# Decayed-score recurrence of the gated linear-attention mixer, reworked to process heads two at a time

A Trainium2 kernel in Tile, reviewed for correctness before it was run.

## The reference

~~~python
import math
import jax, jax.numpy as jnp
from jax import lax
import numpy as np
D_MODEL = 1024
BATCH = 1
SEQ = 512
DEPTH = 2
HG_HEADS = 4
HG_DK = 128
HG_DV = 128
HG_WIDTH = HG_HEADS * HG_DK
HG_CHUNK = 64
AT_HEADS = 8
AT_KV_HEADS = 2
AT_HEAD_DIM = 64
AT_WIDTH = AT_HEADS * AT_HEAD_DIM
AT_KV_WIDTH = AT_KV_HEADS * AT_HEAD_DIM
WINDOW = 128
ATT_BLOCK = 128
N_BRANCH = 2
D_FF = 2816
N_NORMS = 6
EPS = 1e-6
IN_SIZES = (HG_WIDTH, HG_WIDTH, HG_WIDTH, HG_WIDTH,
            AT_WIDTH, AT_KV_WIDTH, AT_KV_WIDTH, D_MODEL, D_MODEL)
D_IN = sum(IN_SIZES)
IN_SPLITS = tuple(int(v) for v in np.cumsum(IN_SIZES)[:-1])
kernel_name = "hybrid_hgrn2_swa_sink_macaron"
def rms_norm(x, gain):
    xf = x.astype(jnp.float32)
    y = xf * lax.rsqrt(jnp.mean(xf * xf, axis=-1, keepdims=True) + EPS)
    return (y * gain.astype(jnp.float32)).astype(x.dtype)
def swiglu(h, w_gate, w_up, w_down):
    return (jax.nn.silu(h @ w_gate) * (h @ w_up)) @ w_down
def alibi_slopes(n_heads):
    idx = jnp.arange(1, n_heads + 1, dtype=jnp.float32)
    return jnp.exp2(-8.0 * idx / n_heads)
def hgrn2_mixer(q, f_logit, i, g_out, lb, head_gain):
    B, S, _ = q.shape
    dt = q.dtype
    nc = S // HG_CHUNK
    lb = lb.astype(jnp.float32)
    z = f_logit.astype(jnp.float32)
    log_f = jnp.logaddexp(jnp.log(lb), jnp.log1p(-lb) + jax.nn.log_sigmoid(z))
    k = (1.0 - lb) * jax.nn.sigmoid(-z)
    qf = jax.nn.silu(q.astype(jnp.float32))
    vf = i.astype(jnp.float32)
    def to_chunks(t, d):
        return t.reshape(B, nc, HG_CHUNK, HG_HEADS, d).transpose(1, 0, 3, 2, 4)
    qc, kc, vc, gc = (to_chunks(qf, HG_DK), to_chunks(k, HG_DK),
                      to_chunks(vf, HG_DV), to_chunks(log_f, HG_DK))
    causal = jnp.tril(jnp.ones((HG_CHUNK, HG_CHUNK), dtype=bool))
    def step(state, inp):
        qb, kb, vb, gb = inp
        G = jnp.cumsum(gb, axis=2)
        o_inter = jnp.einsum('bhtd,bhde->bhte', qb * jnp.exp(G), state)
        diff = G[:, :, :, None, :] - G[:, :, None, :, :]
        decay = jnp.exp(jnp.where(causal[:, :, None], diff, -jnp.inf))
        scores = jnp.einsum('bhtd,bhtsd,bhsd->bhts', qb, decay, kb)
        o = o_inter + jnp.einsum('bhts,bhse->bhte', scores, vb)
        G_last = G[:, :, -1:, :]
        new_state = (jnp.exp(G_last[:, :, 0, :])[..., None] * state
                     + jnp.einsum('bhsd,bhse->bhde', kb * jnp.exp(G_last - G), vb))
        return new_state, o
    state0 = jnp.zeros((B, HG_HEADS, HG_DK, HG_DV), jnp.float32)
    _, o = lax.scan(step, state0, (qc, kc, vc, gc))
    o = o.transpose(1, 0, 3, 2, 4).reshape(B, S, HG_HEADS, HG_DV)
    o = o * lax.rsqrt(jnp.mean(o * o, axis=-1, keepdims=True) + EPS) * head_gain.astype(jnp.float32)
    o = o.reshape(B, S, HG_WIDTH) * jax.nn.silu(g_out.astype(jnp.float32))
    return o.astype(dt)
def swa_sink_attention(q, k, v, sinks):
    B, S, _ = q.shape
    dt = q.dtype
    L = ATT_BLOCK
    nb = S // L
    G = AT_HEADS // AT_KV_HEADS
    qb = q.reshape(B, nb, L, AT_KV_HEADS, G, AT_HEAD_DIM)
    kb = k.reshape(B, nb, L, AT_KV_HEADS, AT_HEAD_DIM)
    vb = v.reshape(B, nb, L, AT_KV_HEADS, AT_HEAD_DIM)
    pad = ((0, 0), (1, 0), (0, 0), (0, 0), (0, 0))
    kk = jnp.concatenate([jnp.pad(kb[:, :-1], pad), kb], axis=2)
    vv = jnp.concatenate([jnp.pad(vb[:, :-1], pad), vb], axis=2)
    s = jnp.einsum('bnqhgd,bnkhd->bnhgqk', qb, kk).astype(jnp.float32) * (AT_HEAD_DIM ** -0.5)
    qi = jnp.arange(L)[:, None] + L
    kj = jnp.arange(2 * L)[None, :]
    dist = qi - kj
    in_window = (dist >= 0) & (dist < WINDOW)
    key_exists = (jnp.arange(nb)[:, None] * L + kj - L) >= 0
    mask = in_window[None] & key_exists[:, None, :]
    slopes = alibi_slopes(AT_HEADS).reshape(AT_KV_HEADS, G)
    s = s - slopes[:, :, None, None] * dist.astype(jnp.float32)
    s = jnp.where(mask[None, :, None, None], s, -jnp.inf)
    sink = jnp.broadcast_to(sinks.astype(jnp.float32).reshape(AT_KV_HEADS, G)[None, None, :, :, None, None],
                            s.shape[:-1] + (1,))
    p = jax.nn.softmax(jnp.concatenate([s, sink], axis=-1), axis=-1)[..., :-1]
    out = jnp.einsum('bnhgqk,bnkhd->bnqhgd', p.astype(dt), vv)
    return out.reshape(B, S, AT_WIDTH)
def setup_inputs(seed: int = 0) -> dict:
    key = jax.random.key(seed)
    ks = jax.random.split(key, 16)
    f32 = jnp.float32
    def w(k, shape, fan_in):
        return jax.random.normal(k, shape, f32) * (fan_in ** -0.5)
    return {
        "x": jax.random.normal(ks[0], (BATCH, SEQ, D_MODEL), f32),
        "norm_gains": 1.0 + 0.1 * jax.random.normal(ks[1], (DEPTH, N_NORMS, D_MODEL), f32),
        "w_ffn1_gate": w(ks[2], (DEPTH, D_MODEL, D_FF), D_MODEL),
        "w_ffn1_up": w(ks[3], (DEPTH, D_MODEL, D_FF), D_MODEL),
        "w_ffn1_down": w(ks[4], (DEPTH, D_FF, D_MODEL), D_FF),
        "w_in": w(ks[5], (DEPTH, D_MODEL, D_IN), D_MODEL),
        "hgrn_lower_bounds": jax.random.normal(ks[6], (DEPTH, HG_WIDTH), f32),
        "hgrn_head_gain": 1.0 + 0.1 * jax.random.normal(ks[7], (DEPTH, HG_DV), f32),
        "attn_sinks": 0.5 * jax.random.normal(ks[8], (DEPTH, AT_HEADS), f32),
        "w_branch_hgrn": w(ks[9], (DEPTH, HG_WIDTH, D_MODEL), HG_WIDTH),
        "w_branch_attn": w(ks[10], (DEPTH, AT_WIDTH, D_MODEL), AT_WIDTH),
        "w_out": w(ks[11], (DEPTH, D_MODEL, D_MODEL), D_MODEL),
        "w_ffn2_gate": w(ks[12], (DEPTH, D_MODEL, D_FF), D_MODEL),
        "w_ffn2_up": w(ks[13], (DEPTH, D_MODEL, D_FF), D_MODEL),
        "w_ffn2_down": w(ks[14], (DEPTH, D_FF, D_MODEL), D_FF),
    }
def reference(x, norm_gains, w_ffn1_gate, w_ffn1_up, w_ffn1_down, w_in, hgrn_lower_bounds,
              hgrn_head_gain, attn_sinks, w_branch_hgrn, w_branch_attn, w_out,
              w_ffn2_gate, w_ffn2_up, w_ffn2_down):
    lb_all = jnp.cumsum(jax.nn.softmax(hgrn_lower_bounds.astype(jnp.float32), axis=0), axis=0)
    lb_all = lb_all - lb_all[0:1]
    for l in range(DEPTH):
        gn = norm_gains[l]
        h = rms_norm(x, gn[0])
        x = x + 0.5 * rms_norm(swiglu(h, w_ffn1_gate[l], w_ffn1_up[l], w_ffn1_down[l]), gn[1])
        h = rms_norm(x, gn[2])
        proj = h @ w_in[l]
        hq, hf, hi, hg, aq, ak, av, gate_a, gate_b = jnp.split(proj, IN_SPLITS, axis=-1)
        y_hg = hgrn2_mixer(hq, hf, hi, hg, lb_all[l], hgrn_head_gain[l]) @ w_branch_hgrn[l]
        y_at = swa_sink_attention(aq, ak, av, attn_sinks[l]) @ w_branch_attn[l]
        mixed = jax.nn.sigmoid(gate_a) * y_hg + jax.nn.sigmoid(gate_b) * y_at
        x = x + rms_norm(mixed @ w_out[l], gn[3])
        h = rms_norm(x, gn[4])
        x = x + 0.5 * rms_norm(swiglu(h, w_ffn2_gate[l], w_ffn2_up[l], w_ffn2_down[l]), gn[5])
    return x
_drawn_inputs = setup_inputs
def setup_inputs(seed=0):
    import zlib
    import numpy as np
    out = dict(_drawn_inputs(seed))
    spreads = {}
    factors = {'attn_sinks': 3.018}
    for name, (base, spread) in spreads.items():
        noise = np.random.default_rng([zlib.crc32(name.encode()), seed]).standard_normal(out[name].shape)
        drawn = base * np.exp(spread * noise) if base else spread * noise
        out[name] = __import__('jax').numpy.asarray(drawn.astype(out[name].dtype))
    for name, factor in factors.items():
        out[name] = (out[name] * factor).astype(out[name].dtype)
    return out
~~~

## The kernel before

This version passed the check below.

Parts that the change does not touch are left out, as marked.

~~~python
from contextlib import ExitStack
import concourse.bass as bass
import concourse.tile as tile
from concourse import mybir
from concourse._compat import with_exitstack
F32 = mybir.dt.float32
F32R = mybir.dt.float32r
I32 = mybir.dt.int32
AF = mybir.ActivationFunctionType
ALU = mybir.AluOpType
AX = mybir.AxisListType
PSUM = bass.MemoryType.PSUM
P = 128
D = 1024
S = 512
DEPTH = 2
KT = D // P
TT = S // P
D_FF = 2816
FT = D_FF // P
H = 4
NH = 8
HD = 64
EPS = 1e-6
LEVELS = (1, 2, 4, 8, 16, 32, 64)
MASKS = [(m, n) for b in LEVELS[:-1:2] for m, n in ((b, b), (2 * b, 2 * b), (2 * b, b))] + [(64, 64)]
SLOTS = 61
WAIT = dict(
    first=0.0, spread=2300.0, squares=1700.0, lay=34500.0, laid=770.0, normed=7600.0, final=2600.0,
    head=2600.0, level=1720.0, chunks=1270.0, blocks=350.0, norm=2370.0, gate=8000.0,
    values=1200.0, scores=2000.0, exp=9000.0, shares=4500.0, turn=1900.0, turned=3000.0, rest=1200.0, lent=3500.0, apart=4000.0, block=2000.0, pair=4000.0, att0=1260.0, att1=12300.0,
)
W32, WS, AHEAD, TAIL, PLAIN, FIRST, EARLY, LATE = 4, 6, 3, 4, 4, 7, 4, 8
TURN = 0
LEAD = 8
ORDER = ("p1", "p6", "p2", "p7", "p5", "p4", "p3")
DMAS = ()
HEADS = (0, 4, 1, 5, 2, 6, 3, 7)
@with_exitstack
def trunk(ctx: ExitStack, tc: tile.TileContext, xin, wall, gains, lbT, hgain, sinks, c_dist, c_mask, c_ident, out):
    nc = tc.nc
    cp = ctx.enter_context(tc.tile_pool(name="cp", bufs=1))
    sb = ctx.enter_context(tc.tile_pool(name="sb", bufs=1))
    ps = ctx.enter_context(tc.tile_pool(name="ps", bufs=1, space=PSUM))
    dr = ctx.enter_context(tc.tile_pool(name="dr", bufs=1, space=bass.MemoryType.DRAM))
    ctx.enter_context(
        tc.manual_schedule(
            engines={mybir.EngineType.PE}
        )
    )
    seq = [0]
    def nm(s):
        seq[0] += 1
        return f"{s}_{seq[0]}"
    def big(dt=F32, shape=None):
        return sb.tile(shape or [P, S], dt, tag="s", name=nm("s"), bufs=SLOTS)
    def small(shape, tag, bufs=4, dt=F32):
        return sb.tile(shape, dt, tag=tag, name=nm(tag), bufs=bufs)
    def acc():
        return ps.tile([P, S], F32, tag="acc", name=nm("acc"), bufs=5)
    def aux():
        return ps.tile([P, S], F32, tag="aux", name=nm("aux"), bufs=3)
    def const(shape, name, dt=F32):
        return cp.tile(shape, dt, tag=name, name=name)
    class Order:
        def __init__(self):
            self.t = 0.0
            self.rest = 0.0
            self.cos = []
        def spawn(self, gen, delay=0.0):
            self.cos.append([self.t + delay, len(self.cos), gen])
        def step(self, c):
            t = self.t = max(self.t, c[0])
            try:
                wait = next(c[2])
                c[0] = self.t + wait
            except StopIteration:
                self.cos.remove(c)
            if self.t > t:
                self.rest = self.t + WAIT["rest"]
        def poll(self):
            while self.t >= self.rest:
                ready = [c for c in self.cos if c[0] <= self.t]
                if not ready:
                    break
                self.step(min(ready, key=lambda c: c[0]))
        def until(self, cond):
            self.poll()
            while not cond():
                self.step(min(self.cos, key=lambda c: c[0]))
    order = Order()
    def mm(o, lhsT, rhs, start, stop):
        nc.tensor.matmul(o, lhsT, rhs, start=start, stop=stop)
        n = 1
        for d in rhs.shape[1:]:
            n *= d
        if rhs.dtype == F32:
            order.t += max(n / 2.4, 27.0) * (2 if lhsT.shape[1] == 64 and n < 256 else 4)
        else:
            order.t += max(n / 2.4, 107.0)
    def transpose(o, src):
        nc.tensor.transpose(o, src, ident)
        order.t += 107.0
    g_sb = const([P, DEPTH, 6, KT], "g_sb")
    nc.scalar.dma_start(g_sb, gains)
    xs = [big() for _ in range(KT)]
    nc.sync.dma_start(xs[0], xin[:, 0, :])
    x_d = dr.tile([TT, 2, P, S], F32, name="x_d")
    rows_d = dr.tile([DEPTH * 6 * KT, P], F32, name="rows_d")
    ones = const([P, P], "ones")
    nc.vector.memset(ones, 1.0)
    eps_t = const([P, 1], "eps_t")
    nc.vector.memset(eps_t, EPS)
    p = aux()
    for _ in range(15):
        mm(p[:, :P], ones, ones, True, True)
    pin = tc.keep_in_program_order
    class Item:
        def __init__(self, kind, u, left=8):
            self.kind, self.u, self.left = kind, u, left
    class Stream:
        def __init__(self):
            self.n, self.wall = 0, 0
            self.items = []
# ... lines 125 to 144 left out
        def gates(self):
            u, v, h = self.n, self.wall, (slice(0, D // 2), slice(D // 2, D))
            self.src[u + 1] = [(h[0], wall[v + 1][:, h[1]]), (h[1], wall[v + 2][:, h[0]])]
            self.src[u + 2] = [(h[0], wall[v + 1][:, h[0]]), (h[1], wall[v + 2][:, h[1]])]
# ... lines 149 to 184 left out
        def load(self, upto):
            while self.dma < min(upto, self.n):
                w = sb.tile([P, D], F32, tag="w32", name=nm("w32"), bufs=W32)
# ... lines 188 to 203 left out
        def quarter(self, it):
# ... lines 205 to 208 left out
            elif it.kind == "p6":
                t = sb.tile([P, D], F32, tag="tt", name=nm("tt"), bufs=2)
# ... lines 211 to 223 left out
            it.hi = sb.tile([P, D], F32R, tag="whi", name=nm("whi"), bufs=WS)
            it.lo = sb.tile([P, D], F32R, tag="wlo", name=nm("wlo"), bufs=WS)
# ... lines 226 to 238 left out
        def split(self):
# ... lines 240 to 244 left out
            it.hi = sb.tile([P, D], F32R, tag="whi", name=nm("whi"), bufs=WS)
            it.lo = sb.tile([P, D], F32R, tag="wlo", name=nm("wlo"), bufs=WS)
# ... lines 247 to 252 left out
            if it.kind == "b":
                self.t13 = sb.tile([P, D], F32, tag="tt", name=nm("tt"), bufs=2)
# ... lines 255 to 257 left out
            elif it.kind == "c":
                t = sb.tile([P, D], F32, tag="tt", name=nm("tt"), bufs=2)
# ... lines 260 to 285 left out
        def need(self, i):
# ... lines 287 to 290 left out
            return self.items[i]
        def next(self, n=1, uses=1):
            c = self.c
            assert c + n <= 8
# ... lines 295 to 300 left out
        def whole(self):
# ... lines 302 to 304 left out
            return it
        def block(self, it, c):
            return it, 1, it.hi[:, c * P : (c + 1) * P], it.lo[:, c * P : (c + 1) * P]
        def used(self, b):
# ... lines 309 to 312 left out
    ws = Stream()
    def mm3(o, st, mv, start, stop):
        mm(o, st[0], mv[0], start, False)
        mm(o, st[0], mv[1], False, False)
        mm(o, st[1], mv[0], False, stop)
    def wmm(o, b, mv, start, stop, poll=True):
        mm3(o, b[2:], mv, start, stop)
        ws.used(b)
        if poll:
            order.poll()
    def cut(pair, c):
        return pair[0][:, c], pair[1][:, c]
    def split(src, scale=None, to=None):
        hi, lo = to or (big(F32R), big(F32R))
        if scale is None:
# ... lines 328 to 339 left out
    HALF = (slice(0, S // 2), slice(S // 2, S))
    WHOLE = slice(0, S)
    class Squares:
        def __init__(self):
            self.sum = None
        def add(self, src, c=WHOLE, first=False):
            if self.sum is None:
                self.sum = big()
            if first:
                nc.scalar.activation(out=self.sum[:, c], in_=src, func=AF.Square)
            else:
                sq = big()
                nc.scalar.activation(out=sq[:, c], in_=src, func=AF.Square)
                nc.vector.tensor_tensor(self.sum[:, c], self.sum[:, c], sq[:, c], op=ALU.add)
    def rstd(sq, box, wait):
        n = sq.shape[-1] // P
        c = aux()
# ... lines 357 to 360 left out
        with tc.high_priority(offset=int(WAIT["first"])):
# ... lines 362 to 366 left out
            )
        yield WAIT[wait]
        b = aux()
        mm(b[:, : n * P], ones, dg[:, :n, :].rearrange("p a b -> p (a b)"), True, True)
        box.append(b)
    def quarter_sums(a11, a12, a21, a22, flip=False):
# ... lines 373 to 381 left out
        return s, t
    def pair_split(v, how=split):
        return how(v, to=(big(F32R, [P, 2, S // 2]), big(F32R, [P, 2, S // 2])))
    class Quarters:
# ... lines 386 to 390 left out
    class First(Quarters):
        def __init__(self):
            self.h = []
            self.have = [0, 0]
# ... lines 395 to 442 left out
    class Pre(Quarters):
        def __init__(self, l, n):
            self.l, self.n = l, n
            self.h = []
# ... lines 447 to 459 left out
        def raw(self, half, i):
            return [cut(self.h[k + 4 * i], HALF[half]) for k in range(4)]
        def turn(self, half, get):
            c = HALF[half]
            for kp in range(KT // 2):
# ... lines 465 to 484 left out
    def squares(v, o):
        junk = big()
        pin(nc.scalar.activation(out=junk, in_=v, func=AF.Square, accum_out=o))
    def root(ss, n):
        t = small([P, 2], "rt", 8)
        nc.vector.tensor_scalar(t[:, 0:1], ss[:, 0:1], 1.0 / n, EPS, op0=ALU.mult, op1=ALU.add)
# ... lines 491 to 493 left out
    class Late(Quarters):
        def __init__(self, src, k0):
            self.src, self.k0 = src, k0
            self.x1, self.x56, self.x37, self.t = [], [], [], []
# ... lines 498 to 512 left out
    def down(src, kt, l, n, nxt, fast):
# ... lines 514 to 516 left out
        def ready(n):
            for i in range(min(n, kt)):
                if not isinstance(src[i], tuple):
                    src[i] = split(src[i])
        def halves(w, i):
            return w.rearrange("p (m two c) -> p m two c", two=2, c=P)[:, :, i, :]
        def piece(b, t, h, j, i):
# ... lines 524 to 526 left out
        def fetch():
            g = sb.tile([P, D], F32, tag="tt", name=nm("grow"), bufs=2)
# ... lines 529 to 583 left out
        def post(t):
            half(t, 1)
            rc = root(ss[t], D)
            for h in range(2):
                nc.vector.scalar_tensor_tensor(xt[t][h], yg[t][h], rc, xt[t][h], op0=ALU.mult, op1=ALU.add)
                if pre:
                    nc.sync.dma_start(x_d[t, h], xt[t][h])
        def norm(t):
            s = small([P, 2], "ss2", 12)
            for h in range(2):
# ... lines 594 to 596 left out
            for h in range(2):
                nc.vector.tensor_scalar(pre.xn[t][h], xt[t][h], rc, None, op0=ALU.mult)
        def rest():
            yield WAIT["normed"]
            pre.turn(1, lambda kp: acc() if kp == 0 else aux())
# ... lines 602 to 624 left out
    def quarters(late, y):
        def product(n, o, start, stop=True):
            its = [ws.whole(), ws.whole()]
            for k in range(4):
# ... lines 629 to 636 left out
        def add(o, a, b):
            for t in range(2):
                nc.vector.tensor_tensor(o[t], a[t], b[t], op=ALU.add)
            return o
        def two(f):
            return [f(), f()]
        late.more(2)
# ... lines 644 to 649 left out
        product(2, [y[t][0] for t in (0, 1)], False, False)
        add(u3, product(7, two(acc), True), u2)
        p = product(5, two(aux), True)
        add(c12, p, u2)
        add(c22, p, u3)
        product(4, [y[t][0] for t in (2, 3)], False, False)
        for t in range(TT):
            y[t][1] = aux() if t > 1 else acc()
        product(3, [y[t][1] for t in (0, 1)], True, False)
        return [[(p1, u3)[t // 2][t % 2], (c12, c22)[t // 2][t % 2]] for t in range(TT)]
    def quad(pre, halves):
        o = [acc() for _ in range(4)]
        blocks = {}
        ws.pinned = halves
        for half in (0, 1) if halves else (None,):
            c = WHOLE if half is None else HALF[half]
            for k in range(KT):
                order.until(lambda: pre.have[half or 0] > k)
                for j in range(4):
                    if (k, j) not in blocks:
                        blocks[k, j] = ws.next(uses=2 if halves else 1)
                    wmm(o[j][:, c], blocks[k, j], cut(pre.h[k], c), k == 0, k == KT - 1)
            ws.pinned = False
        return o
    def project(pre, get=acc):
        o = get()
        for k in range(KT):
            wmm(o, ws.next(), pre.h[k], k == 0, k == KT - 1)
        return o
    def project_tok(pre):
        o = [acc() for _ in range(TT)]
        for k in range(KT):
            b = ws.next(4, TT)
            for tt in range(TT):
                mm3(o[tt], cut(pre.h[k], slice(tt * P, (tt + 1) * P)), b[2:], k == 0, k == KT - 1)
                ws.used(b)
                order.poll()
        return o
    H2 = S // 2
    def sevenths(pre, between=lambda: None):
        def product(o, it, c, n):
            x = pre.operand(n)
            for k in range(4):
                wmm(o, ws.block(it, c + k), x[k], k == 0, k == 3)
        p1, p26, p57, p43 = acc()[:, :H2], acc(), acc(), aux()
        s, v = big()[:, :H2], big(F32, [P, 2, H2])
        m = sb.tile([P, 4, H2], F32, tag="m", name=nm("m"), bufs=1)
        w = ws.whole()
        product(p1, w, 0, 1)
        nc.scalar.copy(s, p1)
        product(p26[:, :H2], w, 4, 2)
        between()
# ... lines 702 to 706 left out
        pairs = [p.rearrange("p (i t) -> p i t", i=2) for p in (p26, p57, p43)]
        nc.vector.tensor_tensor(m[:, 0:4:2, :], pairs[0], s.unsqueeze(1).to_broadcast([P, 2, H2]), op=ALU.add)
        nc.vector.tensor_tensor(v, pairs[1], m[:, 2:3, :].to_broadcast([P, 2, H2]), op=ALU.add)
        w = ws.whole()
        product(p43[:, H2:], w, 4, 3)
# ... lines 712 to 715 left out
    def fast(pre, a, start):
        def early():
            if j == FT - 1:
                for i in range(EARLY):
                    a[i] = split(a[i])
        for j in range(start, FT):
            m = sevenths(pre, early)
            z = big(F32, [P, 2, H2])
            nc.scalar.activation(out=m[:, 0:2, :], in_=m[:, 0:2, :], func=AF.Silu)
            nc.vector.scalar_tensor_tensor(z, m[:, 0:2, :], -1.0, m[:, 2:4, :], op0=ALU.mult, op1=ALU.mult)
            a.append(z.rearrange("p i t -> p (i t)"))
    def ffn(l, n, pre, nxt, halves=True):
        a = []
        def gated(og, ou):
            z, u = big(), big()
            if first:
                pin(nc.vector.tensor_tensor(z, og, pre.rb, op=ALU.mult))
                nc.scalar.activation(out=z, in_=z, func=AF.Silu)
                nc.vector.tensor_tensor(u, ou, pre.rb, op=ALU.mult)
                nc.vector.tensor_tensor(u, u, z, op=ALU.mult)
            else:
                nc.scalar.activation(out=z, in_=og, func=AF.Silu)
                pin(nc.vector.tensor_tensor(u, ou, z, op=ALU.mult))
            a.append(u)
        first = isinstance(pre, First)
        o = quad(pre, halves)
        if first:
            o.append(project(pre))
            o.append(project(pre, aux))
            order.until(lambda: pre.rb is not None)
        if not first:
            pre.sums()
            pre.sums()
        for j in range(2):
            gated(o[2 * j], o[2 * j + 1])
        if first:
            gated(o[4], o[5])
            for j in range(3, FIRST):
                if j > 3:
                    order.until(lambda: pre.laid)
                    pre.sums()
                if j == 4:
                    pre.sums()
                gated(project(pre), project(pre))
            fast(pre, a, FIRST)
        else:
            for j in range(2, PLAIN):
                pre.sums()
                gated(project(pre), project(pre))
            fast(pre, a, PLAIN)
        return down(a, FT, l, n + 1, nxt, True)
    def recurrence_scores(q, f, kz, box):
        qa = big()
        nc.vector.tensor_tensor(qa, q, f, op=ALU.mult)
        sd = big(F32, [P, TT, P])
        nc.gpsimd.memset(sd[64:, :, :64], 0.0)
        own = sd[:, :, 64:]
        pr = big()
        prod, off = f, 0
        def halves(t, b):
            v = t.rearrange("p (n two b) -> p n two b", two=2, b=b)
            return v[:, :, 0, :], v[:, :, 1, :]
        def odd(t, b):
            return t.rearrange("p (x n two b) -> p x n two b", x=2 * TT, two=2, b=b)[:, :, :, 1, :]
        def dense(t, b):
            return t.rearrange("p x (n b) -> p x n b", b=b)
        def spread(v, b):
            return v.to_broadcast([P, v.shape[1], b])
        def place(b, m, lv, g):
            nc.vector.copy_predicated(
                own.rearrange("p c (n two b) -> p c n two b", two=2, b=b)[:, :, :, 1, :],
                mask[:, m, :].rearrange("p (n b) -> p n b", b=b).unsqueeze(1).to_broadcast([P, TT, 32 // b, b]),
                dense(lv[:, :, g * 32 : g * 32 + 32], b),
            )
        def meet(b):
            nonlocal prod, off
            n = S // (2 * b)
            pv = prod.rearrange("p (n two) -> p n two", two=2)
            kv, qw = halves(kz, b)[0], halves(qa, b)[1]
            nc.vector.tensor_tensor(qw, qw, spread(pv[:, :, 0:1], b), op=ALU.mult)
            yield
            nc.vector.tensor_tensor(kv, kv, spread(pv[:, :, 1:2], b), op=ALU.mult)
            nxt = pr[:, off : off + n]
            nc.vector.tensor_tensor(nxt, pv[:, :, 0], pv[:, :, 1], op=ALU.mult)
            prod, off = nxt, off + n
        for i, b in enumerate(LEVELS[:-1:2]):
            mv = sb.tile([P, 2 * TT, 96], F32, tag="tt", name=nm("mv"), bufs=2)
            nc.scalar.copy(dense(mv[:, :, :32], b), odd(qa, b))
            first = meet(b)
            next(first)
            nc.scalar.copy(dense(mv[:, :, 32:64], 2 * b), odd(qa, 2 * b))
            way = prod.rearrange("p (x n four) -> p x n four", x=2 * TT, four=4)[:, :, :, 1:2]
            nc.vector.tensor_tensor(
                dense(mv[:, :, 64:96], 2 * b), odd(qa, 2 * b), way.to_broadcast([P, 2 * TT, 16 // b, 2 * b]), op=ALU.mult
            )
            yield WAIT["pair"]
            p0 = None if i else aux()
            lv = aux()[:, : TT * 96].rearrange("p (c t) -> p c t", t=96)
            for c in range(TT):
                for h in range(2):
                    r, x = slice(64 * h, 64 * h + 64), 2 * c + h
                    if not i:
                        mm(p0[r, x // 2 * 64 : x // 2 * 64 + 64], kz[:, x * 64 : x * 64 + 64], q[:, x * 64 : x * 64 + 64], True, True)
                for h in range(2):
                    r, x = slice(64 * h, 64 * h + 64), 2 * c + h
                    mm(lv[r, c, :], kz[:, x * 64 : x * 64 + 64], mv[:, x, :], True, True)
            next(first, None)
            for _ in meet(2 * b):
                pass
            if i == 0:
                nc.vector.tensor_tensor(
                    own, p0[:, : TT * 64].rearrange("p (c t) -> p c t", c=TT),
                    half_ident.unsqueeze(1).to_broadcast([P, TT, 64]), op=ALU.mult,
                )
            place(b, 3 * i, lv, 0)
            place(2 * b, 3 * i + 1, lv, 1)
            place(2 * b, 3 * i + 2, lv, 2)
            yield WAIT["level"]
        b = LEVELS[-1]
        lv = aux()
        for c in range(TT):
            mm(lv[:b, c * b : (c + 1) * b], kz[:, c * P : c * P + b], qa[:, c * P + b : (c + 1) * P], True, True)
        for _ in meet(b):
            pass
        nc.scalar.copy(sd[:b, :, :b], sd[:b, :, b:])
        nc.scalar.copy(sd[:b, :, b:], lv[:b, : TT * b].rearrange("p (c t) -> p c t", c=TT))
        yield WAIT["level"]
        s1 = big(F32, [P, 2, P])
        p1 = aux()
        for i, (s, t) in enumerate(((0, 1), (2, 3))):
            mm(p1[:, i * P : (i + 1) * P], kz[:, s * P : (s + 1) * P], qa[:, t * P : (t + 1) * P], True, True)
        for s, t in ((0, 1), (2, 3)):
            ks, qt = kz[:, s * P : (s + 1) * P], qa[:, t * P : (t + 1) * P]
            nc.vector.tensor_scalar(ks, ks, prod[:, t : t + 1], None, op0=ALU.mult)
            nc.vector.tensor_scalar(qt, qt, prod[:, s : s + 1], None, op0=ALU.mult)
        nc.scalar.copy(s1, p1[:, : 2 * P].rearrange("p (c t) -> p c t", c=2))
        yield WAIT["chunks"]
        s2 = big(F32, [P, 2, 2 * P])
        p2 = aux()
        for s in range(2):
            mm(p2[:, s * 256 : (s + 1) * 256], kz[:, s * P : (s + 1) * P], qa[:, 256:512], True, True)
        nc.scalar.copy(s2, p2.rearrange("p (c t) -> p c t", c=2))
        def block(s, t):
            if s == t:
                return sd[:, s, :]
            if (s, t) in ((0, 1), (2, 3)):
                return s1[:, s // 2, :]
            return s2[:, s, (t - 2) * P : (t - 1) * P]
        box.append(block)
        yield WAIT["blocks"]
    def mixer(l, pre, nxt):
        vs, gs = [], []
        oa = [None] * H
        def head(i, ph, pq):
            f, k, q, th = big(), big(), big(), big()
            nc.scalar.activation(out=f, in_=ph, func=AF.Sigmoid)
            nc.scalar.activation(out=k, in_=ph, func=AF.Sigmoid, scale=-1.0)
            nc.scalar.activation(out=th, in_=pq, func=AF.Sigmoid)
            nc.vector.tensor_scalar(f, f, oml[:, l, i : i + 1], lb[:, l, i : i + 1], op0=ALU.mult, op1=ALU.add)
            nc.vector.tensor_scalar(k, k, oml[:, l, i : i + 1], None, op0=ALU.mult)
            nc.vector.tensor_tensor(q, pq, th, op=ALU.mult)
            def run():
                yield WAIT["head"]
                box = []
                yield from recurrence_scores(q, f, k, box)
                if len(vs) < TT:
                    while len(vs) < TT:
                        yield 500.0
                    yield WAIT["lent"] + i * WAIT["apart"]
                block = box[0]
                po = aux()
                for t in range(TT):
                    for s in range(t + 1):
                        mm(po[:, t * P : (t + 1) * P], block(s, t), vs[s][:, i * P : (i + 1) * P], s == 0, s == t)
                pov = po.rearrange("p (t d) -> p t d", t=TT)
                sq = big()
                nc.scalar.activation(out=sq, in_=po, func=AF.Square)
                ss = small([P, TT], "ss")
                nc.vector.tensor_reduce(ss, sq.rearrange("p (t d) -> p t d", t=TT), axis=AX.X, op=ALU.add)
                nc.scalar.activation(out=ss, in_=ss, func=AF.Sqrt, bias=eps_t, scale=1.0 / P)
                nc.vector.reciprocal(ss, ss)
                o = big(F32, [P, TT, P])
                nc.vector.tensor_tensor(o, pov, ss.unsqueeze(2).to_broadcast([P, TT, P]), op=ALU.mult)
                yield WAIT["norm"]
                while len(gs) < TT:
                    yield 500.0
                for t in range(TT):
                    nc.vector.tensor_tensor(o[:, t, :], o[:, t, :], gs[t][:, i * P : (i + 1) * P], op=ALU.mult)
                yield WAIT["gate"]
                pt = aux()
                for t in range(TT):
                    transpose(pt[:, t * P : (t + 1) * P], o[:, t, :])
                oa[i] = split(pt)
            order.spawn(run())
        o = quad(pre, True)
        for i in range(2):
            head(i, o[2 * i], o[2 * i + 1])
        kS = split(project(pre))
        qS = [split(project(pre), HD**-0.5) for _ in range(4)]
        vT = big()
        nc.scalar.copy(vT, project(pre))
        va = big()
        bhi = [big(F32R) for _ in range(4)]
        blo = [big(F32R) for _ in range(4)]
        left = [TT]
        def values():
            yield WAIT["values"]
            vp = aux()
            for tt in range(TT):
                transpose(vp[:, tt * P : (tt + 1) * P], vT[:, tt * P : (tt + 1) * P])
            nc.scalar.copy(va, vp)
        def attend(n):
            K = 256 if n else P
            k0 = (n - 1) * P if n else 0
            qc = slice(n * P, (n + 1) * P)
            mxs = small([P, NH], "mxs")
            sc = {}
            for j in range(2):
                pe = [aux() for _ in range(2)]
                for h in range(2):
                    for e in range(2):
                        r = slice(e * HD, (e + 1) * HD)
                        o, i, kc = pe[e][:, h * 256 : h * 256 + K], 2 * j + h, slice(k0, k0 + K)
                        mm3(o, [t[r, qc] for t in qS[i]], [t[r, kc] for t in kS], True, True)
                for e in range(2):
                    s = sc[j, e] = big(F32, [P, 2, 256])
                    for h in range(2):
# ... lines 943 to 947 left out
                    i = 4 * j + e
                    nc.vector.tensor_reduce(mxs[:, i : i + 3 : 2], s[:, :, :K], axis=AX.X, op=ALU.max)
                yield WAIT["scores"]
            nc.vector.tensor_tensor(mxs, mxs, sink[:, l, :], op=ALU.max)
            neg = small([P, NH], "neg")
            nc.vector.tensor_scalar(neg, mxs, -1.0, None, op0=ALU.mult)
            es = small([P, NH], "es")
            nc.vector.tensor_tensor(es, sink[:, l, :], mxs, op=ALU.subtract)
            nc.scalar.activation(out=es, in_=es, func=AF.Exp)
            den = small([P, NH], "den")
            for (j, e), s in sc.items():
                for h in range(2):
                    i = 4 * j + 2 * h + e
                    nc.scalar.activation(
                        out=s[:, h, :K], in_=s[:, h, :K], func=AF.Exp, bias=neg[:, i : i + 1], accum_out=den[:, i : i + 1]
                    )
            yield WAIT["exp"]
            nc.vector.tensor_tensor(den, den, es, op=ALU.add)
            nc.vector.reciprocal(den, den)
            for (j, e), s in sc.items():
                i = 4 * j + e
                nc.vector.tensor_tensor(
                    s[:, :, :K], s[:, :, :K], den[:, i : i + 3 : 2].unsqueeze(2).to_broadcast([P, 2, K]), op=ALU.mult
                )
            yield WAIT["shares"]
            nk = K // P
            pt = {}
            for b in range(nk):
                pe = [aux() for _ in range(2)]
                for e in range(2):
                    for i in range(4):
                        transpose(pe[e][:, i * P : (i + 1) * P], sc[i // 2, e][:, i % 2, b * P : (b + 1) * P])
                for e in range(2):
                    pt[b, e] = big()
                for e in range(2):
                    nc.scalar.copy(pt[b, e], pe[e])
                yield WAIT["turn" if b < nk - 1 else "turned"]
            po = aux()
            for b in range(nk):
                for e in range(2):
                    v0 = (n - nk + 1 + b) * P + e * HD
                    mm(po[e * HD : (e + 1) * HD, :], va[:, v0 : v0 + HD], pt[b, e], b == 0, b == nk - 1)
            for k in range(4):
                nc.scalar.copy(bhi[k][:, qc], po[:, k * P : (k + 1) * P])
            for k in range(4):
                nc.vector.tensor_tensor(
                    blo[k][:, qc], po[:, k * P : (k + 1) * P], bhi[k][:, qc].bitcast(F32), op=ALU.subtract
                )
            left[0] -= 1
        def attention(blocks):
            for n in blocks:
                yield from attend(n)
                yield WAIT["block"]
        order.spawn(values())
        order.spawn(attention((0, 2)), WAIT["att0"])
        order.spawn(attention((1, 3)), WAIT["att1"])
        for i, p in enumerate(project_tok(pre)):
            v = big()
            (nc.vector.tensor_copy if i % 2 else nc.scalar.copy)(v, p)
            vs.append(v)
        for p in project_tok(pre):
            g = big()
            nc.scalar.activation(out=g, in_=p, func=AF.Tanh, scale=0.5)
            nc.vector.scalar_tensor_tensor(g, g, 1.0, p, op0=ALU.add, op1=ALU.mult)
            gv = g.rearrange("p (i d) -> p i d", i=H)
            nc.vector.tensor_tensor(gv, gv, hgh[:, l : l + 1, :].to_broadcast([P, H, P]), op=ALU.mult)
            gs.append(g)
        for i in range(2, H):
            head(i, project(pre), project(pre))
        def branch(get):
            p = project(pre)
            g = big()
            nc.scalar.activation(out=g, in_=p, func=AF.Tanh, scale=0.5)
            p = acc()
            src = get()
            for k in range(4):
                wmm(p, ws.next(), src[k], k == 0, k == 3)
            nc.vector.scalar_tensor_tensor(g, g, 1.0, p, op0=ALU.add, op1=ALU.mult)
            return g
        def branches(get):
            v = sevenths(pre)
            src = get()
            for i in range(2):
                g = big(F32, [P, 2, H2])
                nc.scalar.activation(out=g, in_=v[:, 2 * i : 2 * i + 2, :], func=AF.Tanh, scale=-0.5 if i else 0.5)
                p = acc()
                for k in range(4):
                    wmm(p, ws.next(), src[k], k == 0, k == 3)
                g = g.rearrange("p i t -> p (i t)")
                nc.vector.scalar_tensor_tensor(g, g, 1.0, p, op0=ALU.add, op1=ALU.mult)
                yield g
        def attended():
            order.until(lambda: left[0] == 0)
            return list(zip(bhi, blo))
        def recurred():
            order.until(lambda: None not in oa)
            return oa
        part = []
        for m in range(LATE):
            if m >= LATE - 4:
                pre.sums()
            part.append(branch(attended))
        part += [g for m in range(LATE, KT, 2) for g in branches(attended)]
        mixed = []
        for m in range(0, KT, 2):
            for g in branches(recurred):
                nc.vector.tensor_tensor(g, g, part[len(mixed)], op=ALU.add)
                mixed.append(split(g, 0.5))
        return down(mixed, KT, l, 3, nxt, False)
    for l in range(DEPTH):
        for n in (0, 2, 4):
# ... lines 1059 to 1063 left out
            else:
# ... lines 1065 to 1067 left out
                ws.pairs(FT - p)
                ws.rows(FT, True)
    pre = First()
    for k in range(KT):
# ... lines 1072 to 1076 left out
    nc.sync.dma_start(ident, c_ident)
    half_ident = const([P, 64], "half_ident")
    nc.sync.dma_start(half_ident[:64], c_ident[:64, :64])
    nc.sync.dma_start(half_ident[64:], c_ident[64:, 64:])
    dist = const([P, 256], "dist")
    nc.sync.dma_start(dist, c_dist)
    mask = const([P, len(MASKS) - 1, 32], "mask", I32)
    for h in range(2):
        nc.sync.dma_start(mask[64 * h : 64 * h + 64], c_mask[64 * h : 64 * h + 64, :-1, 32 * h : 32 * h + 32])
# ... lines 1086 to 1091 left out
    for k in range(KT):
        pre.add(k)
        if k in (0, 2, 4):
            ws.split()
        if k > 2:
            pre.square(k - 3)
# ... lines 1098 to 1105 left out
    def gain_rows():
        pin(nc.vector.tensor_scalar(hgh, hgh, 0.5, None, op0=ALU.mult))
        pin(nc.vector.tensor_tensor(mx, lb_in[:, 0, :], lb_in[:, 1, :], op=ALU.max))
        for l in range(DEPTH):
            nc.vector.tensor_tensor(ex[:, l, :], lb_in[:, l, :], mx, op=ALU.subtract)
        nc.scalar.activation(out=ex, in_=ex, func=AF.Exp)
        nc.vector.tensor_tensor(sm, ex[:, 0, :], ex[:, 1, :], op=ALU.add)
        nc.vector.reciprocal(sm, sm)
        for l in range(DEPTH):
            nc.vector.tensor_tensor(ex[:, l, :], ex[:, l, :], sm.unsqueeze(1)[:, 0, :], op=ALU.mult)
        nc.vector.tensor_tensor(lb[:, 0, :], ex[:, 0, :], ex[:, 0, :], op=ALU.subtract)
        nc.vector.tensor_tensor(cum, ex[:, 0, :], ex[:, 1, :], op=ALU.add)
# ... lines 1118 to 1121 left out
        for n in (1, 5):
            nc.vector.tensor_scalar(t[:, :, n, :], t[:, :, n, :], 0.5, None, op0=ALU.mult)
        yield 16000.0
        p = aux()
        nr = DEPTH * 6 * KT
        transpose(p[:nr, :P], t.rearrange("p a b c -> p (a b c)"))
        r = const([nr, P], "grows")
        nc.scalar.copy(r, p[:nr, :P])
        nc.sync.dma_start(rows_d, r)
    order.spawn(pre.finish(), 22000.0)
    order.spawn(gain_rows(), 30000.0)
    order.spawn(pre.lay(), WAIT["lay"])
    for l in range(DEPTH):
# ... lines 1135 to 1138 left out
def _layout(inputs):
    import numpy as np
    f = {k: np.asarray(v) for k, v in inputs.items()}
    def quads(w):
        k, m = w.shape
        return w.reshape(k // 256, 2, P, m).transpose(0, 2, 1, 3).reshape(k // 256, P, 2 * m)
    def blocks(w):
        k, m = w.shape
        return w.reshape(k // P, P, m // P, P).transpose(1, 2, 0, 3).reshape(P, k // P * m)
# ... lines 1148 to 1188 left out
def kernel(**inputs):
# ... lines 1190 to 1194 left out
    args = {
        k: nc.dram_tensor(k, a.shape, mybir.dt.from_np(a.dtype), kind="ExternalInput").ap() for k, a in arrays.items()
    }
    out = nc.dram_tensor("y", (P, KT, S), F32, kind="ExternalOutput").ap()
# ... lines 1199 to 1204 left out
~~~

## The change

The score computation for each recurrence head becomes a `Scores` object, and one coroutine now drives two heads in lockstep. The TensorE work of both heads is issued back to back at each level, and the first-level, 64-wide and chunk-pair products of the two heads share PSUM banks. There are then fewer, larger interruptions of the weight stream, and the waits (`level`, `last`, `lent`) are retuned to the longer steps. Output products stay per head and are spawned `apart` from each other once the scores of both heads exist.

~~~diff
--- before.py
+++ after.py
@@ -26,10 +26,10 @@
 MASKS = [(m, n) for b in LEVELS[:-1:2] for m, n in ((b, b), (2 * b, 2 * b), (2 * b, b))] + [(64, 64)]
 SLOTS = 61
 WAIT = dict(
     first=0.0, spread=2300.0, squares=1700.0, lay=34500.0, laid=770.0, normed=7600.0, final=2600.0,
-    head=2600.0, level=1720.0, chunks=1270.0, blocks=350.0, norm=2370.0, gate=8000.0,
-    values=1200.0, scores=2000.0, exp=9000.0, shares=4500.0, turn=1900.0, turned=3000.0, rest=1200.0, lent=3500.0, apart=4000.0, block=2000.0, pair=4000.0, att0=1260.0, att1=12300.0,
+    head=2600.0, level=5000.0, last=3400.0, chunks=1270.0, blocks=350.0, norm=2370.0, gate=8000.0,
+    values=1200.0, scores=2000.0, exp=9000.0, shares=4500.0, turn=1900.0, turned=3000.0, rest=1200.0, lent=4200.0, apart=4000.0, block=2000.0, pair=4000.0, att0=1260.0, att1=12300.0,
 )
 W32, WS, AHEAD, TAIL, PLAIN, FIRST, EARLY, LATE = 4, 6, 3, 4, 4, 7, 4, 8
 TURN = 0
 LEAD = 8
@@ -763,154 +763,167 @@
                 pre.sums()
                 gated(project(pre), project(pre))
             fast(pre, a, PLAIN)
         return down(a, FT, l, n + 1, nxt, True)
-    def recurrence_scores(q, f, kz, box):
-        qa = big()
-        nc.vector.tensor_tensor(qa, q, f, op=ALU.mult)
-        sd = big(F32, [P, TT, P])
-        nc.gpsimd.memset(sd[64:, :, :64], 0.0)
-        own = sd[:, :, 64:]
-        pr = big()
-        prod, off = f, 0
-        def halves(t, b):
+    class Scores:
+        def __init__(self, q, f, kz):
+            self.q, self.kz, self.prod, self.off = q, kz, f, 0
+            self.qa = big()
+            nc.vector.tensor_tensor(self.qa, q, f, op=ALU.mult)
+            self.sd = big(F32, [P, TT, P])
+            nc.gpsimd.memset(self.sd[64:, :, :64], 0.0)
+            self.own = self.sd[:, :, 64:]
+            self.pr = big()
+        def halves(self, t, b):
             v = t.rearrange("p (n two b) -> p n two b", two=2, b=b)
             return v[:, :, 0, :], v[:, :, 1, :]
-        def odd(t, b):
-            return t.rearrange("p (x n two b) -> p x n two b", x=2 * TT, two=2, b=b)[:, :, :, 1, :]
-        def dense(t, b):
+        def odd(self, b):
+            return self.qa.rearrange("p (x n two b) -> p x n two b", x=2 * TT, two=2, b=b)[:, :, :, 1, :]
+        def dense(self, t, b):
             return t.rearrange("p x (n b) -> p x n b", b=b)
-        def spread(v, b):
-            return v.to_broadcast([P, v.shape[1], b])
-        def place(b, m, lv, g):
+        def place(self, b, m, g):
             nc.vector.copy_predicated(
-                own.rearrange("p c (n two b) -> p c n two b", two=2, b=b)[:, :, :, 1, :],
+                self.own.rearrange("p c (n two b) -> p c n two b", two=2, b=b)[:, :, :, 1, :],
                 mask[:, m, :].rearrange("p (n b) -> p n b", b=b).unsqueeze(1).to_broadcast([P, TT, 32 // b, b]),
-                dense(lv[:, :, g * 32 : g * 32 + 32], b),
+                self.dense(self.lv[:, :, g * 32 : g * 32 + 32], b),
             )
-        def meet(b):
-            nonlocal prod, off
+        def queries(self, b):
+            qw, pv = self.halves(self.qa, b)[1], self.prod.rearrange("p (n two) -> p n two", two=2)
+            nc.vector.tensor_tensor(qw, qw, pv[:, :, 0:1].to_broadcast([P, S // (2 * b), b]), op=ALU.mult)
+        def keys(self, b):
             n = S // (2 * b)
-            pv = prod.rearrange("p (n two) -> p n two", two=2)
-            kv, qw = halves(kz, b)[0], halves(qa, b)[1]
-            nc.vector.tensor_tensor(qw, qw, spread(pv[:, :, 0:1], b), op=ALU.mult)
-            yield
-            nc.vector.tensor_tensor(kv, kv, spread(pv[:, :, 1:2], b), op=ALU.mult)
-            nxt = pr[:, off : off + n]
+            kv, pv = self.halves(self.kz, b)[0], self.prod.rearrange("p (n two) -> p n two", two=2)
+            nc.vector.tensor_tensor(kv, kv, pv[:, :, 1:2].to_broadcast([P, n, b]), op=ALU.mult)
+            nxt = self.pr[:, self.off : self.off + n]
             nc.vector.tensor_tensor(nxt, pv[:, :, 0], pv[:, :, 1], op=ALU.mult)
-            prod, off = nxt, off + n
+            self.prod, self.off = nxt, self.off + n
+        def before(self, b):
+            self.mv = mv = sb.tile([P, 2 * TT, 96], F32, tag="tt", name=nm("mv"), bufs=2)
+            nc.scalar.copy(self.dense(mv[:, :, :32], b), self.odd(b))
+            self.queries(b)
+            nc.scalar.copy(self.dense(mv[:, :, 32:64], 2 * b), self.odd(2 * b))
+            way = self.prod.rearrange("p (x n four) -> p x n four", x=2 * TT, four=4)[:, :, :, 1:2]
+            nc.vector.tensor_tensor(
+                self.dense(mv[:, :, 64:96], 2 * b), self.odd(2 * b), way.to_broadcast([P, 2 * TT, 16 // b, 2 * b]), op=ALU.mult
+            )
+        def products(self, p0):
+            self.lv = aux()[:, : TT * 96].rearrange("p (c t) -> p c t", t=96)
+            for c in range(TT):
+                for o, w, src in ((p0, 64, self.q), (self.lv, 96, None)):
+                    if o is None:
+                        continue
+                    for h in range(2):
+                        r, x = slice(64 * h, 64 * h + 64), 2 * c + h
+                        rhs = self.mv[:, x, :] if src is None else src[:, x * 64 : x * 64 + 64]
+                        mm(o[r, c, :], self.kz[:, x * 64 : x * 64 + 64], rhs, True, True)
+        def after(self, b, i, p0):
+            self.keys(b)
+            self.queries(2 * b)
+            self.keys(2 * b)
+            if p0 is not None:
+                nc.vector.tensor_tensor(self.own, p0, half_ident.unsqueeze(1).to_broadcast([P, TT, 64]), op=ALU.mult)
+            for g in range(3):
+                self.place(2 * b if g else b, 3 * i + g, g)
+    def recurrence_scores(heads, box):
+        hs = [Scores(*h) for h in heads]
         for i, b in enumerate(LEVELS[:-1:2]):
-            mv = sb.tile([P, 2 * TT, 96], F32, tag="tt", name=nm("mv"), bufs=2)
-            nc.scalar.copy(dense(mv[:, :, :32], b), odd(qa, b))
-            first = meet(b)
-            next(first)
-            nc.scalar.copy(dense(mv[:, :, 32:64], 2 * b), odd(qa, 2 * b))
-            way = prod.rearrange("p (x n four) -> p x n four", x=2 * TT, four=4)[:, :, :, 1:2]
-            nc.vector.tensor_tensor(
-                dense(mv[:, :, 64:96], 2 * b), odd(qa, 2 * b), way.to_broadcast([P, 2 * TT, 16 // b, 2 * b]), op=ALU.mult
-            )
+            for h in hs:
+                h.before(b)
             yield WAIT["pair"]
-            p0 = None if i else aux()
-            lv = aux()[:, : TT * 96].rearrange("p (c t) -> p c t", t=96)
-            for c in range(TT):
-                for h in range(2):
-                    r, x = slice(64 * h, 64 * h + 64), 2 * c + h
-                    if not i:
-                        mm(p0[r, x // 2 * 64 : x // 2 * 64 + 64], kz[:, x * 64 : x * 64 + 64], q[:, x * 64 : x * 64 + 64], True, True)
-                for h in range(2):
-                    r, x = slice(64 * h, 64 * h + 64), 2 * c + h
-                    mm(lv[r, c, :], kz[:, x * 64 : x * 64 + 64], mv[:, x, :], True, True)
-            next(first, None)
-            for _ in meet(2 * b):
-                pass
+            p0 = [None, None]
             if i == 0:
-                nc.vector.tensor_tensor(
-                    own, p0[:, : TT * 64].rearrange("p (c t) -> p c t", c=TT),
-                    half_ident.unsqueeze(1).to_broadcast([P, TT, 64]), op=ALU.mult,
-                )
-            place(b, 3 * i, lv, 0)
-            place(2 * b, 3 * i + 1, lv, 1)
-            place(2 * b, 3 * i + 2, lv, 2)
+                p0 = aux().rearrange("p (n c t) -> p n c t", n=2, c=TT)
+                p0 = [p0[:, n] for n in range(2)]
+            for h, p in zip(hs, p0):
+                h.products(p)
+            for h, p in zip(hs, p0):
+                h.after(b, i, p)
             yield WAIT["level"]
         b = LEVELS[-1]
-        lv = aux()
-        for c in range(TT):
-            mm(lv[:b, c * b : (c + 1) * b], kz[:, c * P : c * P + b], qa[:, c * P + b : (c + 1) * P], True, True)
-        for _ in meet(b):
-            pass
-        nc.scalar.copy(sd[:b, :, :b], sd[:b, :, b:])
-        nc.scalar.copy(sd[:b, :, b:], lv[:b, : TT * b].rearrange("p (c t) -> p c t", c=TT))
-        yield WAIT["level"]
-        s1 = big(F32, [P, 2, P])
+        lv = aux()[:b].rearrange("p (n c t) -> p n c t", n=2, c=TT)
+        for n, h in enumerate(hs):
+            for c in range(TT):
+                mm(lv[:, n, c, :], h.kz[:, c * P : c * P + b], h.qa[:, c * P + b : (c + 1) * P], True, True)
+        for n, h in enumerate(hs):
+            h.queries(b)
+            h.keys(b)
+            nc.scalar.copy(h.sd[:b, :, :b], h.sd[:b, :, b:])
+            nc.scalar.copy(h.sd[:b, :, b:], lv[:, n])
+        yield WAIT["last"]
         p1 = aux()
-        for i, (s, t) in enumerate(((0, 1), (2, 3))):
-            mm(p1[:, i * P : (i + 1) * P], kz[:, s * P : (s + 1) * P], qa[:, t * P : (t + 1) * P], True, True)
-        for s, t in ((0, 1), (2, 3)):
-            ks, qt = kz[:, s * P : (s + 1) * P], qa[:, t * P : (t + 1) * P]
-            nc.vector.tensor_scalar(ks, ks, prod[:, t : t + 1], None, op0=ALU.mult)
-            nc.vector.tensor_scalar(qt, qt, prod[:, s : s + 1], None, op0=ALU.mult)
-        nc.scalar.copy(s1, p1[:, : 2 * P].rearrange("p (c t) -> p c t", c=2))
+        for n, h in enumerate(hs):
+            for i, (s, t) in enumerate(((0, 1), (2, 3))):
+                mm(p1[:, (2 * n + i) * P : (2 * n + i + 1) * P], h.kz[:, s * P : (s + 1) * P], h.qa[:, t * P : (t + 1) * P], True, True)
+        for n, h in enumerate(hs):
+            h.s1 = big(F32, [P, 2, P])
+            for s, t in ((0, 1), (2, 3)):
+                ks, qt = h.kz[:, s * P : (s + 1) * P], h.qa[:, t * P : (t + 1) * P]
+                nc.vector.tensor_scalar(ks, ks, h.prod[:, t : t + 1], None, op0=ALU.mult)
+                nc.vector.tensor_scalar(qt, qt, h.prod[:, s : s + 1], None, op0=ALU.mult)
+            nc.scalar.copy(h.s1, p1[:, 2 * n * P : 2 * (n + 1) * P].rearrange("p (c t) -> p c t", c=2))
         yield WAIT["chunks"]
-        s2 = big(F32, [P, 2, 2 * P])
-        p2 = aux()
-        for s in range(2):
-            mm(p2[:, s * 256 : (s + 1) * 256], kz[:, s * P : (s + 1) * P], qa[:, 256:512], True, True)
-        nc.scalar.copy(s2, p2.rearrange("p (c t) -> p c t", c=2))
-        def block(s, t):
+        for h in hs:
+            h.s2 = big(F32, [P, 2, 2 * P])
+            p2 = aux()
+            for s in range(2):
+                mm(p2[:, s * 256 : (s + 1) * 256], h.kz[:, s * P : (s + 1) * P], h.qa[:, 256:512], True, True)
+            nc.scalar.copy(h.s2, p2.rearrange("p (c t) -> p c t", c=2))
+        def block(h, s, t):
             if s == t:
-                return sd[:, s, :]
+                return h.sd[:, s, :]
             if (s, t) in ((0, 1), (2, 3)):
-                return s1[:, s // 2, :]
-            return s2[:, s, (t - 2) * P : (t - 1) * P]
-        box.append(block)
+                return h.s1[:, s // 2, :]
+            return h.s2[:, s, (t - 2) * P : (t - 1) * P]
+        box.extend(lambda s, t, h=h: block(h, s, t) for h in hs)
         yield WAIT["blocks"]
     def mixer(l, pre, nxt):
         vs, gs = [], []
         oa = [None] * H
-        def head(i, ph, pq):
+        def head(ph, pq, i):
             f, k, q, th = big(), big(), big(), big()
             nc.scalar.activation(out=f, in_=ph, func=AF.Sigmoid)
             nc.scalar.activation(out=k, in_=ph, func=AF.Sigmoid, scale=-1.0)
             nc.scalar.activation(out=th, in_=pq, func=AF.Sigmoid)
             nc.vector.tensor_scalar(f, f, oml[:, l, i : i + 1], lb[:, l, i : i + 1], op0=ALU.mult, op1=ALU.add)
             nc.vector.tensor_scalar(k, k, oml[:, l, i : i + 1], None, op0=ALU.mult)
             nc.vector.tensor_tensor(q, pq, th, op=ALU.mult)
-            def run():
-                yield WAIT["head"]
-                box = []
-                yield from recurrence_scores(q, f, k, box)
-                if len(vs) < TT:
-                    while len(vs) < TT:
-                        yield 500.0
-                    yield WAIT["lent"] + i * WAIT["apart"]
-                block = box[0]
-                po = aux()
-                for t in range(TT):
-                    for s in range(t + 1):
-                        mm(po[:, t * P : (t + 1) * P], block(s, t), vs[s][:, i * P : (i + 1) * P], s == 0, s == t)
-                pov = po.rearrange("p (t d) -> p t d", t=TT)
-                sq = big()
-                nc.scalar.activation(out=sq, in_=po, func=AF.Square)
-                ss = small([P, TT], "ss")
-                nc.vector.tensor_reduce(ss, sq.rearrange("p (t d) -> p t d", t=TT), axis=AX.X, op=ALU.add)
-                nc.scalar.activation(out=ss, in_=ss, func=AF.Sqrt, bias=eps_t, scale=1.0 / P)
-                nc.vector.reciprocal(ss, ss)
-                o = big(F32, [P, TT, P])
-                nc.vector.tensor_tensor(o, pov, ss.unsqueeze(2).to_broadcast([P, TT, P]), op=ALU.mult)
-                yield WAIT["norm"]
-                while len(gs) < TT:
+            return q, f, k
+        def outputs(i, block):
+            po = aux()
+            for t in range(TT):
+                for s in range(t + 1):
+                    mm(po[:, t * P : (t + 1) * P], block(s, t), vs[s][:, i * P : (i + 1) * P], s == 0, s == t)
+            pov = po.rearrange("p (t d) -> p t d", t=TT)
+            sq = big()
+            nc.scalar.activation(out=sq, in_=po, func=AF.Square)
+            ss = small([P, TT], "ss")
+            nc.vector.tensor_reduce(ss, sq.rearrange("p (t d) -> p t d", t=TT), axis=AX.X, op=ALU.add)
+            nc.scalar.activation(out=ss, in_=ss, func=AF.Sqrt, bias=eps_t, scale=1.0 / P)
+            nc.vector.reciprocal(ss, ss)
+            o = big(F32, [P, TT, P])
+            nc.vector.tensor_tensor(o, pov, ss.unsqueeze(2).to_broadcast([P, TT, P]), op=ALU.mult)
+            yield WAIT["norm"]
+            while len(gs) < TT:
+                yield 500.0
+            for t in range(TT):
+                nc.vector.tensor_tensor(o[:, t, :], o[:, t, :], gs[t][:, i * P : (i + 1) * P], op=ALU.mult)
+            yield WAIT["gate"]
+            pt = aux()
+            for t in range(TT):
+                transpose(pt[:, t * P : (t + 1) * P], o[:, t, :])
+            oa[i] = split(pt)
+        def run(i, heads):
+            yield WAIT["head"]
+            box = []
+            yield from recurrence_scores(heads, box)
+            if len(vs) < TT:
+                while len(vs) < TT:
                     yield 500.0
-                for t in range(TT):
-                    nc.vector.tensor_tensor(o[:, t, :], o[:, t, :], gs[t][:, i * P : (i + 1) * P], op=ALU.mult)
-                yield WAIT["gate"]
-                pt = aux()
-                for t in range(TT):
-                    transpose(pt[:, t * P : (t + 1) * P], o[:, t, :])
-                oa[i] = split(pt)
-            order.spawn(run())
+                yield WAIT["lent"]
+            for n in range(2):
+                order.spawn(outputs(i + n, box[n]), n * WAIT["apart"])
         o = quad(pre, True)
-        for i in range(2):
-            head(i, o[2 * i], o[2 * i + 1])
+        order.spawn(run(0, [head(o[2 * i], o[2 * i + 1], i) for i in range(2)]))
         kS = split(project(pre))
         qS = [split(project(pre), HD**-0.5) for _ in range(4)]
         vT = big()
         nc.scalar.copy(vT, project(pre))
@@ -1011,10 +1024,9 @@
             nc.vector.scalar_tensor_tensor(g, g, 1.0, p, op0=ALU.add, op1=ALU.mult)
             gv = g.rearrange("p (i d) -> p i d", i=H)
             nc.vector.tensor_tensor(gv, gv, hgh[:, l : l + 1, :].to_broadcast([P, H, P]), op=ALU.mult)
             gs.append(g)
-        for i in range(2, H):
-            head(i, project(pre), project(pre))
+        order.spawn(run(2, [head(project(pre), project(pre), i) for i in range(2, H)]))
         def branch(get):
             p = project(pre)
             g = big()
             nc.scalar.activation(out=g, in_=p, func=AF.Tanh, scale=0.5)
~~~

## The check

The check is the build for the chip, then a run in the instruction-level simulator with its race detector on. The run must end, and the outputs must be finite and agree with the reference within bounds. The ways it can end:

A. it passes
B. a data race: two accesses to the same memory (SBUF, PSUM or DRAM) that nothing orders, a PSUM bank conflict among them
C. a semaphore race: a wait that different increments can meet, or an increment or clear that is not ordered with a wait and can change what the wait sees
D. deadlock or hang: instructions wait on each other for ever, whether the build finds the cycle, the simulator stops, or the run times out
E. NaN or inf turns up in an output or on the way
F. wrong values: finite, but they differ from the reference by more than the check allows
G. a read of memory that was never written or still holds another tile's data, or an access out of bounds
H. the build refuses the kernel: no space, an operand or instruction that the hardware rules do not allow, or a check of the builder such as low-precision accumulation
I. the chip stops the program with an error

## The review, before the run

**Algebra against the old generator.** The old `meet(b)` scaled queries, paused, scaled keys, then advanced `prod`.
- `before` does copy `odd(b)`, `queries(b)`, copy `odd(2 * b)`, then the `way` product on the un-advanced `prod`. This is the same order as before.
- `after` does `keys(b)`, `queries(2 * b)`, `keys(2 * b)`, then the three places. `self.place(2 * b if g else b, 3 * i + g, g)` reproduces `(b,3i,0)`, `(2b,3i+1,1)`, `(2b,3i+2,2)`.
- `pr` receives 256+128+64+32+16+8+4 = 508 of 512 columns, so `h.prod` ends with four entries, as `h.prod[:, t : t + 1]` needs.
- `head` returns `q, f, k`, which matches `Scores(q, f, kz)`. The lambda binds `h=h`, so each box entry keeps its own head.

**PSUM shapes and written bytes.**
- `p0` is 2×4×64 = 512 columns, one bank. Both 64-partition halves of every column group are written before the read.
- `lv` per head is 4×96 = 384 columns, all written.
- The 64-wide `lv` is 64 partitions × 2×4×64 columns, and `lv[:, n]` reads only what head `n` wrote.
- `p1` column groups `(2 * n + i) * P` cover 0 to 511.
- Every one of these products has start and stop both true. The Trainium skill's PSUM page says a starting matmul clears status bits over the bank, not data, so sharing a bank between heads loses nothing.

**Shared banks across engines.** All `products` precede all `after` calls. The VectorE read of `p0[:, 0]` therefore follows head 1's TensorE writes in code, and same-bank tracking orders the pair. For the 64-wide `lv` and for `p1`, only ScalarE reads, after both heads' matmuls. In-place updates of `kz` and `qa` follow the matmuls that read them and carry tracked dependences.

**`aux`, three slots: the place that deserves the least trust.** The first trip holds `p0`, `lv` of head 0 and `lv` of head 1 together, which is all three.
- A fourth `aux` live across that step would stop TensorE at head 1's `lv`. `p0` cannot be released until head 1's matmuls run.
- `attend`, `values` and `outputs` read their `aux` tiles before the next yield.
- The only long holder nearby is `p43` in `sevenths`. With `LATE = 8`, the eight branches after heads 2 and 3 are plain, about 61 µs of stream time. The first trip comes about 8 µs after the spawn, and all head work ends near 65 µs on the model clock. The first `sevenths` starts near 74 µs.

**`tt`, two slots.** Two `mv` tiles are live per level. The old heads 0 and 1 had the same peak, because their steps without TensorE work ran back to back. Head 0's products precede head 1's in TensorE order, and both precede the next pair's first write. The last `mv` reader is about 32 µs after the spawn. The split-ahead of the first `b` item, three items early, falls well after 50 µs.

**`s`, 61 slots.** Heads 2 and 3 now finish later and meet `pre.sums()`.
- At the `m = 5` sums, persistent tiles are: `h` 16, earlier sums about 4, `bhi`/`blo` 8, `part` 5, `oa` 4, `vs`+`gs` 8, and `sd`/`s1`/`s2` for two heads 6. That is 51.
- Four new tiles and the temporaries bring this to about 57 to 60. The body of `sums` is not shown, so the four per call is inferred from `pair_split`.
- The other peak is the last attention block while head 2's `f, k, q, th` appear, at about 59. Head 2 no longer starts `qa, sd, pr` there, so this spot is looser than before.

**Coroutine control.** `run` waits on `vs`, which the main stream fills without calling `until`. `outputs` is spawned before `run` ends, so `until(None not in oa)` always has a coroutine to step. `WAIT["last"]` exists. The list of `head(project(pre), project(pre), i)` is evaluated before the spawn, in the same weight order as before.

**Numerics.** The products, dtypes and order of scaling are the same, with no new accumulation.

Chances: A 0.86, B 0.02, C 0.01, D 0.05, E 0.01, F 0.02, G 0.01, H 0.02, I 0.00.
Forecast: A

## The result

The version passed the check. It also gave the right result on a Trainium2 chip.

## Why

The run shows that it holds. No failing try is printed, so every broken variant below is reasoned from the code and not run.

**`aux`, three slots.** TensorE alone is under `manual_schedule`, so its order is code order. In the first trip `p0` is written first, then head 0's `lv`, then head 1's `lv`, which makes three tiles.
- Head 1's `lv` is first written inside its `products`, right after its first `p0` columns. `p0` cannot be freed then, because head 1's remaining `p0` columns come later in TensorE order.
- Head 0's `lv` is held too. `place` writes `own` after the `p0` multiply, and that multiply comes after head 1's `products` in code and reads the same bank.
- So the third slot must come from tiles that drain without later TensorE work. If this step had only two `aux` slots, the waiter would be head 1's `lv` matmul. The holders, `p0` and head 0's `lv`, would be released only through matmuls later in code, and the build would find a cycle.
- A long-lived tile such as `p43` in `sevenths`, open across `order.poll()`, would have the same effect. `LATE` equals `KT`, both 8, so `range(LATE, KT, 2)` is empty and no `sevenths` runs in `mixer` until the eight plain `branch` calls have been issued. Those take `acc` tiles.
- The other `aux` users in the mixer (`attend`, `values`, `outputs`) issue the readers of each tile without a yield in between, as far as the printed lines show, so their slots come free without later TensorE work unless a reader has to wait for an `s` slot.

**Shared banks.** `p0`, the 64-wide `lv` and `p1` each hold both heads. Every matmul into them passes `True, True`. The Trainium skill's PSUM page says a starting matmul clears status bits over the bank and leaves the data it does not write alone, so one head's products do not erase the other's. An accumulation left open across heads would have had its bits cleared by the other head's starting matmul, and its own next matmul would then have overwritten its partial sum. Both heads' matmuls stand before any reader in code, and Tile orders same-bank pairs.

**Order of scaling.** `products` reads `kz` unscaled at this level, and `keys(b)` comes only in `after`. In `before`, `self.queries(b)` stands between the two `odd` copies, and `way` uses `prod` before `keys` advances it. Moving `keys(b)` between `before` and `products` would give finite but wrong scores. Advancing `prod` before `way` would halve the columns that `way` is cut from, so it would no longer fit its broadcast. The in-place writes carry tracked dependences on the earlier matmuls.

**Coverage.** `p0` is 2×4×64 = 512 columns, with both partition halves written per column group. The four `p1` groups fill 512 columns. `lv[:, n]` has 4×64 columns on 64 partitions, all written. A dropped group would have left bytes never written, which the simulator fills with NaN, or bytes of an earlier tile, which it refuses to read.

**Which head.** `lambda s, t, h=h: block(h, s, t)` binds each head at creation. Without `h=h`, both entries would use the last head, and the even heads' outputs would be wrong.

**`tt`, two slots.** Both heads' `mv` tiles are live across `WAIT["pair"]`, so any weight-stream `tt` tile first written there must wait for one of them. It becomes a cycle if the heads' `products` in turn wait for something that needs that tile, such as a product earlier in TensorE order. The build found none.

**Not settled.** The margins in `s` (61 slots), `tt` and `aux` are not shown, and the stream code that takes `tt` tiles is partly left out. No timing is printed, so whether pairing made the kernel faster is open.

## On a chip

The Trainium skill's PSUM page says that the status bits in PSUM persist between kernels. In the changed code every accumulation group begins with a starting matmul, so it does not depend on that state, and the run on a Trainium2 chip gave the right result.

## The review in hindsight

The review forecast A, and that was right. The deciding step was the slot count for `aux`: "A fourth `aux` live across that step would stop TensorE at head 1's `lv`." It then looked for a tile that could be the fourth, named `p43`, and closed the case by placing the first `sevenths` after the eight plain branches.

Its explanation there was only half of the cycle. It says `p0` cannot be released, but does not say why head 0's `lv` would not free a slot either. That `lv` is read by `place`, which follows the multiply of `p0[:, 0]` into `own`. That multiply stands after head 1's `products` in code and shares their bank. The conclusion does not change.

The `s` count of about 57 to 60 rests partly on inferred bodies, as the review itself marks. The pass agrees with it but does not confirm the number.

## What to carry to other kernels

When two independent chains are put in lockstep and share a PSUM tile, recount the peak of live tiles. The shared tile is released only after the last chain's writes and reads, and under same-bank ordering it can hold the first chain's other tiles as well. With an engine kept in code order, look for any long-lived tile of the same tag that can be open when the lockstep step is issued. Then check that no group starts in a shared bank while another group in the same bank and 32-partition quadrant is still open, that in-place updates stay behind the products that read the old values, and that closures bind their own item.
